# Second feed-forward up phase: blocks of one weight tile prepared during cross-attention, summing DMAs for the first seven-product tile, and a reordered plain pass

A Trainium2 kernel in Tile, reviewed for correctness before it was run.

## The reference

~~~python
import math
import jax, jax.numpy as jnp
from jax import lax
import numpy as np
D_MODEL = 1024
BATCH = 1
SEQ = 1024
DEPTH = 1
D_MIX = 2 * D_MODEL
ATTN_WIDTH = D_MIX // 2
SB_HEAD_DIM = 64
SB_HEADS = ATTN_WIDTH // SB_HEAD_DIM
SB_BLOCK = 128
SSD_WIDTH = D_MIX - ATTN_WIDTH
SSD_HEAD_DIM = 64
SSD_HEADS = SSD_WIDTH // SSD_HEAD_DIM
SSD_GROUPS = 2
SSD_STATE = 128
SSD_CONV_K = 4
SSD_CHUNK = 128
SSD_CONV_CH = SSD_WIDTH + 2 * SSD_GROUPS * SSD_STATE
IN_SPLITS = (ATTN_WIDTH, ATTN_WIDTH, ATTN_WIDTH, SSD_WIDTH, SSD_WIDTH,
             SSD_GROUPS * SSD_STATE, SSD_GROUPS * SSD_STATE, SSD_HEADS)
D_IN = sum(IN_SPLITS)
MEM_LEN = 256
XA_HEADS = 4
XA_HEAD_DIM = D_MODEL // XA_HEADS
D_FF = 2816
EPS = 1e-6
kernel_name = "hybrid_sb_ssd_macaron_layer"
def rmsnorm(x, g):
    x32 = x.astype(jnp.float32)
    y = x32 * lax.rsqrt(jnp.mean(x32 * x32, axis=-1, keepdims=True) + EPS)
    return (y * g.astype(jnp.float32)).astype(x.dtype)
def swiglu(h, w_gu, w_down):
    gu = h @ w_gu
    g, u = jnp.split(gu, 2, axis=-1)
    return (jax.nn.silu(g) * u) @ w_down
def stick_breaking_attention(q, k, v):
    b_, h_, s_, d_ = q.shape
    scale = 1.0 / math.sqrt(d_)
    outs = []
    for i in range(s_ // SB_BLOCK):
        t0, t1 = i * SB_BLOCK, (i + 1) * SB_BLOCK
        qb = q[:, :, t0:t1].astype(jnp.float32)
        kb = k[:, :, :t1].astype(jnp.float32)
        vb = v[:, :, :t1]
        z = jnp.einsum('bhtd,bhsd->bhts', qb, kb) * scale
        t_idx = t0 + jnp.arange(SB_BLOCK)
        s_idx = jnp.arange(t1)
        causal = s_idx[None, :] < t_idx[:, None]
        log_1mb = jnp.where(causal, jax.nn.log_sigmoid(-z), 0.0)
        suffix = lax.cumsum(log_1mb, axis=3, reverse=True) - log_1mb
        log_a = jnp.where(causal, jax.nn.log_sigmoid(z) + suffix, -jnp.inf)
        a = jnp.exp(log_a)
        outs.append(jnp.einsum('bhts,bhsd->bhtd', a, vb.astype(jnp.float32)))
    return jnp.concatenate(outs, axis=2).astype(v.dtype)
def ssd_chunked(xs, dt, a, bmat, cmat):
    b_, s_, h_, p_ = xs.shape
    L, G, N = SSD_CHUNK, SSD_GROUPS, SSD_STATE
    R = h_ // G
    nc = s_ // L
    x = (xs.astype(jnp.float32) * dt[..., None]).reshape(b_, nc, L, G, R, p_)
    adt = (dt * a).reshape(b_, nc, L, G, R).transpose(0, 3, 4, 1, 2)
    a_cs = jnp.cumsum(adt, axis=-1)
    bc = bmat.astype(jnp.float32).reshape(b_, nc, L, G, N)
    cc = cmat.astype(jnp.float32).reshape(b_, nc, L, G, N)
    tri = jnp.tril(jnp.ones((L, L), dtype=bool))
    diff = a_cs[..., :, None] - a_cs[..., None, :]
    lmat = jnp.exp(jnp.where(tri, diff, -jnp.inf))
    cb = jnp.einsum('bclgn,bcsgn->bcgls', cc, bc)
    y_diag = jnp.einsum('bcgls,bgrcls,bcsgrp->bclgrp', cb, lmat, x)
    decay_states = jnp.exp(a_cs[..., -1:] - a_cs)
    states = jnp.einsum('bclgn,bgrcl,bclgrp->bcgrpn', bc, decay_states, x)
    chunk_decay = jnp.exp(a_cs[..., -1])
    def step(h, inp):
        st, dec = inp
        return h * dec[..., None, None] + st, h
    h0 = jnp.zeros_like(states[:, 0])
    _, states_in = lax.scan(step, h0, (jnp.moveaxis(states, 1, 0),
                                       jnp.moveaxis(chunk_decay, -1, 0)))
    states_in = jnp.moveaxis(states_in, 0, 1)
    y_off = jnp.einsum('bclgn,bcgrpn,bgrcl->bclgrp', cc, states_in, jnp.exp(a_cs))
    return (y_diag + y_off).reshape(b_, s_, h_, p_)
def hybrid_mixer(u, w_in, conv_w, conv_b, dt_bias, a_log, d_skip,
                 ssd_norm_g, attn_norm_g, w_out):
    b_, s_, _ = u.shape
    proj = u @ w_in
    q, k, v, z, xs, bm, cm, dt_raw = jnp.split(proj, np.cumsum(IN_SPLITS)[:-1], axis=-1)
    def heads(t):
        return t.reshape(b_, s_, SB_HEADS, SB_HEAD_DIM).transpose(0, 2, 1, 3)
    o_att = stick_breaking_attention(heads(q), heads(k), heads(v))
    o_att = o_att.transpose(0, 2, 1, 3).reshape(b_, s_, ATTN_WIDTH)
    o_att = rmsnorm(o_att, attn_norm_g)
    xbc = jnp.concatenate([xs, bm, cm], axis=-1)
    xbc = lax.conv_general_dilated(
        xbc, conv_w.astype(xbc.dtype)[:, None, :], window_strides=(1,),
        padding=[(SSD_CONV_K - 1, 0)], dimension_numbers=('NWC', 'WIO', 'NWC'),
        feature_group_count=SSD_CONV_CH)
    xbc = jax.nn.silu(xbc + conv_b)
    xs, bm, cm = jnp.split(xbc, [SSD_WIDTH, SSD_WIDTH + SSD_GROUPS * SSD_STATE], axis=-1)
    xs = xs.reshape(b_, s_, SSD_HEADS, SSD_HEAD_DIM)
    bm = bm.reshape(b_, s_, SSD_GROUPS, SSD_STATE)
    cm = cm.reshape(b_, s_, SSD_GROUPS, SSD_STATE)
    dt = jax.nn.softplus(dt_raw.astype(jnp.float32) + dt_bias.astype(jnp.float32))
    a = -jnp.exp(a_log.astype(jnp.float32))
    y = ssd_chunked(xs, dt, a, bm, cm)
    y = y + d_skip.astype(jnp.float32)[:, None] * xs.astype(jnp.float32)
    y = y.reshape(b_, s_, SSD_WIDTH) * jax.nn.silu(z.astype(jnp.float32))
    y = rmsnorm(y.reshape(b_, s_, SSD_GROUPS, SSD_WIDTH // SSD_GROUPS),
                ssd_norm_g.reshape(SSD_GROUPS, SSD_WIDTH // SSD_GROUPS))
    o_ssd = y.reshape(b_, s_, SSD_WIDTH).astype(u.dtype)
    return jnp.concatenate([o_att, o_ssd], axis=-1) @ w_out
def memory_cross_attention(h, mem_n, wq, wkv, wo):
    b_, s_, _ = h.shape
    q = (h @ wq).reshape(b_, s_, XA_HEADS, XA_HEAD_DIM)
    kv = mem_n @ wkv
    k, v = jnp.split(kv, 2, axis=-1)
    k = k.reshape(b_, MEM_LEN, XA_HEADS, XA_HEAD_DIM)
    v = v.reshape(b_, MEM_LEN, XA_HEADS, XA_HEAD_DIM)
    sc = jnp.einsum('bshd,bmhd->bhsm', q.astype(jnp.float32), k.astype(jnp.float32))
    p = jax.nn.softmax(sc / math.sqrt(XA_HEAD_DIM), axis=-1)
    o = jnp.einsum('bhsm,bmhd->bshd', p, v.astype(jnp.float32)).astype(h.dtype)
    return o.reshape(b_, s_, D_MODEL) @ wo
def setup_inputs(seed: int = 0) -> dict:
    key = jax.random.key(seed)
    ks = iter(jax.random.split(key, 40))
    def w(shape, fan_in):
        return jax.random.normal(next(ks), (DEPTH,) + shape, jnp.float32) * fan_in ** -0.5
    def gain(n):
        return 1.0 + 0.02 * jax.random.normal(next(ks), (DEPTH, n), jnp.float32)
    x = jax.random.normal(next(ks), (BATCH, SEQ, D_MODEL), jnp.float32)
    mem = jax.random.normal(next(ks), (BATCH, MEM_LEN, D_MODEL), jnp.float32)
    dt0 = jnp.exp(jax.random.uniform(next(ks), (DEPTH, SSD_HEADS), jnp.float32,
                                     math.log(1e-3), math.log(1e-1)))
    dt_bias = dt0 + jnp.log(-jnp.expm1(-dt0))
    a_log = jnp.log(jax.random.uniform(next(ks), (DEPTH, SSD_HEADS), jnp.float32, 1.0, 16.0))
    return {
        "x": x, "mem": mem,
        "ffn1_pre_g": gain(D_MODEL),
        "ffn1_w_gu": w((D_MODEL, 2 * D_FF), D_MODEL),
        "ffn1_w_down": w((D_FF, D_MODEL), D_FF),
        "ffn1_post_g": gain(D_MODEL),
        "mix_pre_g": gain(D_MODEL),
        "w_in": w((D_MODEL, D_IN), D_MODEL),
        "conv_w": w((SSD_CONV_K, SSD_CONV_CH), SSD_CONV_K),
        "conv_b": 0.02 * jax.random.normal(next(ks), (DEPTH, SSD_CONV_CH), jnp.float32),
        "dt_bias": dt_bias,
        "a_log": a_log,
        "d_skip": 1.0 + 0.1 * jax.random.normal(next(ks), (DEPTH, SSD_HEADS), jnp.float32),
        "ssd_norm_g": gain(SSD_WIDTH),
        "attn_norm_g": gain(ATTN_WIDTH),
        "w_out": w((D_MIX, D_MODEL), D_MIX),
        "mix_post_g": gain(D_MODEL),
        "xa_pre_g": gain(D_MODEL),
        "mem_g": gain(D_MODEL),
        "xa_wq": w((D_MODEL, D_MODEL), D_MODEL),
        "xa_wkv": w((D_MODEL, 2 * D_MODEL), D_MODEL),
        "xa_wo": w((D_MODEL, D_MODEL), D_MODEL),
        "xa_post_g": gain(D_MODEL),
        "ffn2_pre_g": gain(D_MODEL),
        "ffn2_w_gu": w((D_MODEL, 2 * D_FF), D_MODEL),
        "ffn2_w_down": w((D_FF, D_MODEL), D_FF),
        "ffn2_post_g": gain(D_MODEL),
    }
def reference(x, mem, ffn1_pre_g, ffn1_w_gu, ffn1_w_down, ffn1_post_g,
              mix_pre_g, w_in, conv_w, conv_b, dt_bias, a_log, d_skip,
              ssd_norm_g, attn_norm_g, w_out, mix_post_g,
              xa_pre_g, mem_g, xa_wq, xa_wkv, xa_wo, xa_post_g,
              ffn2_pre_g, ffn2_w_gu, ffn2_w_down, ffn2_post_g):
    h = x
    for l in range(DEPTH):
        f = swiglu(rmsnorm(h, ffn1_pre_g[l]), ffn1_w_gu[l], ffn1_w_down[l])
        h = h + 0.5 * rmsnorm(f, ffn1_post_g[l])
        m = hybrid_mixer(rmsnorm(h, mix_pre_g[l]), w_in[l], conv_w[l], conv_b[l],
                         dt_bias[l], a_log[l], d_skip[l], ssd_norm_g[l],
                         attn_norm_g[l], w_out[l])
        h = h + rmsnorm(m, mix_post_g[l])
        c = memory_cross_attention(rmsnorm(h, xa_pre_g[l]), rmsnorm(mem, mem_g[l]),
                                   xa_wq[l], xa_wkv[l], xa_wo[l])
        h = h + rmsnorm(c, xa_post_g[l])
        f = swiglu(rmsnorm(h, ffn2_pre_g[l]), ffn2_w_gu[l], ffn2_w_down[l])
        h = h + 0.5 * rmsnorm(f, ffn2_post_g[l])
    return h
_drawn_inputs = setup_inputs
def setup_inputs(seed=0):
    import zlib
    import numpy as np
    out = dict(_drawn_inputs(seed))
    spreads = {}
    factors = {'ffn1_pre_g': 3.666,
     'ffn1_post_g': 5.249,
     'mix_pre_g': 3.197,
     'conv_b': 3.94,
     'ssd_norm_g': 5.686,
     'attn_norm_g': 5.826,
     'mix_post_g': 4.117,
     'xa_pre_g': 4.922,
     'mem_g': 3.336,
     'xa_post_g': 17.598,
     'ffn2_pre_g': 30.755,
     'ffn2_post_g': 45.034,
     'd_skip': 8.0}
    for name, (base, spread) in spreads.items():
        noise = np.random.default_rng([zlib.crc32(name.encode()), seed]).standard_normal(out[name].shape)
        drawn = base * np.exp(spread * noise) if base else spread * noise
        out[name] = __import__('jax').numpy.asarray(drawn.astype(out[name].dtype))
    for name, factor in factors.items():
        out[name] = (out[name] * factor).astype(out[name].dtype)
    return out
~~~

## The kernel before

This version passed the check below.

Parts that the change does not touch are left out, as marked.

~~~python
from contextlib import ExitStack, contextmanager
import numpy as np
import concourse.bacc as bacc
import concourse.bass as bass
import concourse.tile as tile
from concourse import mybir
from concourse.bass_utils import run_bass_kernel_spmd
F32 = mybir.dt.float32
F32R = mybir.dt.float32r
BF16 = mybir.dt.bfloat16
AF = mybir.ActivationFunctionType
ALU = mybir.AluOpType
AX = mybir.AxisListType
PSUM = bass.MemoryType.PSUM
P = 128
S = 1024
H = 512
KT = 8
D_MODEL = 1024
NFF = 22
PLAIN = 3
MIXED = 6
MEM = 256
EPS = 1e-6
PARAMS = [
# ... lines 26 to 30 left out
PCOL = {}
# ... lines 32 to 35 left out
NPAR = _c
NOSYNC = mybir.DependencyInfo(mybir.DependencyClass.NoSync, mybir.DependencyReason.DATA)
class Kern:
    def __init__(self, nc, tc, ap):
        self.nc, self.tc, self.ap = nc, tc, ap
        self.uid = 0
# ... lines 42 to 49 left out
        self.apart = False
    def nm(self, base):
        self.uid += 1
        return f"{base}_{self.uid}"
    def t(self, pool, shape, dt, tag, bufs=None):
        kw = {} if bufs is None else {"bufs": bufs}
        return pool.tile(shape, dt, tag=tag, name=self.nm(tag), **kw)
    @contextmanager
    def pools(self, tag, left, right):
        with ExitStack() as st:
            def pool(n, **kw):
                return st.enter_context(
                    self.tc.tile_pool(name=self.nm(tag + n), bufs=1, reuse_waits="tile", **kw)
                )
            yield [pool(n) for n in left] + [pool(n, side="right") for n in right] + [pool("ps", space=PSUM)]
    def place(self, pool, n):
        self.t(pool, [P, n // 4], F32, "place")
    def par(self, name, i=0, n=1):
        c, _ = PCOL[name]
        return self.params[:, c + i : c + i + n]
    def _after(self, ins, prev):
        self.tc.add_manual_dep(ins, prev.name, NOSYNC, reason="order on TensorE")
# ... lines 72 to 109 left out
    @contextmanager
    def pinned(self, at):
        self.floating = []
        yield
# ... lines 114 to 158 left out
    def split_once(self, key):
# ... lines 160 to 162 left out
        return self.wsrc(name, int(i))
    def prepare(self, tiles, sp, t0, step):
        nc = self.nc
        work, out = [], []
# ... lines 167 to 198 left out
    def wsrc(self, name, i):
        return self.ready[name, i] if (name, i) in self.ready else self.ap["w_" + name][i]
    def wstream(self, srcs, ahead=1, eng=None):
        q = []
        srcs = list(srcs)
# ... lines 204 to 219 left out
    def mm3(self, ps, pairs, first=True, last=True):
        n = len(pairs)
        for i, (wh, wl, xh, xl) in enumerate(pairs):
            self.mm(ps, wh, xh, first and i == 0, False)
            self.mm(ps, wh, xl, False, False)
            self.mm(ps, wl, xh, False, last and i == n - 1)
    def busy(self, ps, n, after=None):
        cols = 1
        for d in ps.shape[1:]:
# ... lines 229 to 333 left out
    def xl(self, hh, dt):
        return self.t(self.xp, [P, H], dt, f"xl{hh}", bufs=KT + 1)
    def resid(self, hh, step, start=0):
        h = self.h[hh]
        def one(d):
# ... lines 339 to 341 left out
    def post(self, hh, gname, r2, gnext=None, out=None, step=None, spread=True, pins=(23000, 28000), accs=None, tail=None, times=None, idle=0):
# ... lines 343 to 354 left out
        def apply(d):
            F = self.F[hh][d]
# ... lines 357 to 429 left out
    def rows_end(self, hh, out, bank):
# ... lines 431 to 447 left out
        def gain(tb, dh):
            F = self.F[hh][2 * tb + dh]
# ... lines 450 to 457 left out
        def finish(tb, xt, width):
            c = st[:, 0, tb : tb + 1]
            nc.vector.reciprocal(c, c)
            for c0 in range(0, D_MODEL, width):
                F = F_(tb, slice(c0, c0 + width))
# ... lines 463 to 485 left out
    def ffn1(self, wgu, wdn, gpre, gpost, gnext, begin):
# ... lines 487 to 491 left out
        with tc.tile_pool(name=self.nm("up"), bufs=1, reuse_waits="tile") as sp, \
                tc.tile_pool(name=self.nm("ub"), bufs=1, reuse_waits="tile") as sp2:
            self.up_phase(sp, sp2, wgu, gpre, act_d, bank, load, None, (3, 2, 3), rw, begin)
        f1 = st.enter_context(tc.tile_pool(name=self.nm("d1"), bufs=1, reuse_waits="tile", side="right"))
        with tc.tile_pool(name=self.nm("dl"), bufs=1, reuse_waits="tile") as sp, \
                tc.tile_pool(name=self.nm("d0"), bufs=1, reuse_waits="tile", side="right") as f0:
# ... lines 498 to 500 left out
    def ffn2(self, wgu, wdn, gpre, gpost, out):
        tc = self.tc
        with self.pools("f2", ["r"], []) as (rw, dnp):
# ... lines 504 to 509 left out
            with tc.tile_pool(name=self.nm("up"), bufs=1, reuse_waits="tile") as sp, \
                    tc.tile_pool(name=self.nm("ub"), bufs=1, reuse_waits="tile") as sp2:
                self.up_phase(sp, sp2, wgu, gpre, act_d, bank, load, plain, (4, 3, 4), between=lambda pool: self.weight_sums(pool, wdn, sums_d))
            with tc.tile_pool(name=self.nm("dl"), bufs=1, reuse_waits="tile") as sp, \
                    tc.tile_pool(name=self.nm("dr"), bufs=1, reuse_waits="tile", side="right") as fp:
# ... lines 515 to 517 left out
    def up_phase(self, sp, sp2, wgu, gpre, act_d, bank, load, plain, sizes, rw=None, begin=None, between=None):
        nc = self.nc
        NFT, NWC, NBLK = sizes
# ... lines 521 to 524 left out
        if begin:
# ... lines 526 to 528 left out
            for i in range(3):
                first.append(self.wtile(wgu[i]))
                begin(i)
                if i == 0:
                    self.busy(self.norm_bank(), 12)
        S = {n: [(x[:, 0], x[:, 1]) for x in v] for n, v in sums(F32R).items()}
        X = [[(self.XH[hh][k], self.XL[hh][k]) for k in range(KT)] for hh in range(2)]
# ... lines 536 to 538 left out
        def store(f, hh, t):
            o = act_d[f // 2][hh][:, f % 2, :]
            self.later.append((self.clock + 4500, lambda: self.kp(nc.scalar.dma_start(out=o, in_=t))))
        def scaled(t, src, hh):
            nc.vector.tensor_tensor(out=t, in0=src, in1=self.R[hh], op=ALU.mult)
            nc.scalar.activation(t, t, AF.Silu)
        tmp, odd = {}, [0]
        def tiles(n, src):
            if n in early:
                tmp[n] = self.t(rw, [P, 2, H], F32, "raw2", bufs=2)
            else:
                tmp[n] = self.t(sp2, [P, 2, H], F32, "blk", bufs=NBLK)
            for i, (hh, d) in enumerate(src):
                self.kp(nc.gpsimd.dma_start(out=tmp[n][:, i], in_=self.h[hh][d]))
        def scale(x, d):
            self.kp(nc.scalar.activation(x, x, AF.Copy, scale=self.par(gpre, d)))
        def combine(dst, x, d, y, op):
            if begin:
                odd[0] = 1 - odd[0]
                u = self.t(rw, [P, H], F32, ("bh", "bl")[odd[0]])
            else:
                u = self.t(sp, [P, H], F32, "wc", bufs=NWC)
            if d is None:
                self.kp(nc.vector.tensor_tensor(out=u, in0=x, in1=y, op=op))
            else:
# ... lines 564 to 569 left out
        def steps(k):
            a, d = (lambda i=i: tmp["ad", k][:, i] for i in range(2))
            b, c = (lambda i=i: tmp["bc", k][:, i] for i in range(2))
            return [
                lambda: (scale(a(), k), scale(d(), k + 4)),
                lambda: combine(S[1][k], a(), None, d(), ALU.add),
                lambda: combine(S[4][k], b(), k, a(), ALU.add),
                lambda: combine(S[5][k], c(), k + 4, d(), ALU.add),
                lambda: combine(B21[k], c(), k + 4, a(), ALU.subtract),
            ]
        def fetch(k):
            if begin and k == 0:
                self.kp(nc.gpsimd.tensor_copy(self.t(self.tp, [P, 4], F32, "cpost", bufs=2), self.XL[0][KT - 1].bitcast(F32)[:, 0:4]))
            tiles(("ad", k), [(0, k), (1, k + 4)])
            tiles(("bc", k), [(1, k), (0, k + 4)])
        def below(k):
            c, a = (tmp["ca", k][:, i] for i in range(2))
            scale(a, k)
            combine(B21[k], c, k + 4, a, ALU.subtract)
        def again(k):
            tiles(("bd", k), [(1, k), (1, k + 4)])
        def last(k):
            b, d = (tmp["bd", k][:, i] for i in range(2))
            scale(d, k + 4)
            combine(B12[k], b, k, d, ALU.subtract)
        def at(t, f, *args):
            self.later.append((t, lambda: f(*args)))
        def pieces(f):
            G, U = (load(wgu[2 * f + i], [P, KT, P]) for i in range(2))
            G0, G1, U0, U1 = G[:, 0:4], G[:, 4:8], U[:, 0:4], U[:, 4:8]
            work = [
                (G0, G1, ALU.add), (U1, None, None), (G0, U1, ALU.add), (U0, G0, ALU.subtract), (G0, None, None),
                (G1, U1, ALU.subtract), (U0, U1, ALU.add),
            ]
            if f == PLAIN and not begin:
                for n, tag, bufs in ((0, "ts", 1), (2, "tc", 2), (3, "tc", 2)):
                    a, b, op = work[n]
                    t = self.t(sp2, [P, 4, P], F32, tag, bufs=bufs)
                    nc.gpsimd.tensor_tensor(out=t, in0=a, in1=b, op=op)
                    work[n] = t, None, None
            yield
            for a, b, op in work:
                if b is not None:
                    t = self.t(sp, [P, 4, P], F32, "wc", bufs=NWC)
                    nc.gpsimd.tensor_tensor(out=t, in0=a, in1=b, op=op)
                    a = t
                n = self.nblk = (self.nblk + 1) % (6 + NBLK)
                if n < 6:
                    w = self.t(self.wp, [P, 2, 4, P], F32R, ("whi", "wlo")[n % 2], bufs=3)
                else:
                    w = self.t(sp2, [P, 2, 4, P], F32R, "blk", bufs=NBLK)
                self.split(w[:, 0], w[:, 1], a)
                yield w
        def blocks():
            cur = pieces(PLAIN)
            next(cur)
            yield
            for f in range(PLAIN, NFF):
                nxt = None
                for i in range(7):
                    w = next(cur)
                    if i == 0 and f + 1 < NFF:
                        nxt = pieces(f + 1)
                        next(nxt)
                    yield w
                cur = nxt
        ready = []
        def ahead(n):
            for w in Wb:
                if w is not None:
                    ready.append(w)
                if len(ready) >= n:
                    break
        def block():
            ahead(4)
            return ready.pop(0)
        def product(ps, x, more=False):
            w = block()
            self.more = more
            self.mm3(ps, [(w[:, 0, k, :], w[:, 1, k, :], *x[k]) for k in range(4)], not more, True)
            self.more = False
        def seven(f):
            t5, d = (self.t(self.tp, [P, H], F32, f"sq{i}") for i in range(2))
            a = bank()
            product(a, B22)
            with self.urgent():
                nc.scalar.copy(t5, a)
            b = bank()
            product(b, B21)
            with self.urgent():
                nc.vector.tensor_tensor(out=d, in0=b, in1=t5, op=ALU.subtract)
            c = bank()
            if f == PLAIN and not begin:
                self.busy(c, 14)
            product(c, S[1])
            e = es.pop() if es else self.t(sp, [P, H], F32, "e")
            with self.urgent():
                nc.vector.tensor_tensor(out=e, in0=d, in1=c, op=ALU.add)
            m6 = bank()
            product(m6, S[4])
            with self.urgent():
                nc.vector.tensor_tensor(out=e, in0=e, in1=m6, op=ALU.add)
            product(a, B12, True)
            t1 = ft()
            with self.urgent():
                scaled(t1, a, 1)
            with self.urgent():
                nc.vector.tensor_tensor(out=e, in0=e, in1=a, op=ALU.add)
            product(c, S[5], True)
            t0 = ft()
            with self.urgent():
                nc.vector.tensor_tensor(out=t0, in0=d, in1=c, op=ALU.add)
            scaled(t0, t0, 0)
            product(b, B11, True)
            with self.urgent():
                nc.vector.tensor_tensor(out=t0, in0=t0, in1=b, op=ALU.mult)
            with self.urgent():
                x, y = (b, e) if begin else (e, b)
                self.emptied = nc.vector.tensor_tensor(out=e, in0=x, in1=y, op=ALU.subtract).ins
            nc.gpsimd.tensor_tensor(out=t1, in0=t1, in1=e, op=ALU.mult)
            store(f, 0, t0)
            self.stored = nc.gpsimd.dma_start(out=act_d[f // 2][1][:, f % 2, :], in_=t1).ins
        self.nblk = -1
        Wb = blocks()
        t0, dt = (T0 + 12000, 6000) if begin else (T0 + 24000, 6500)
        early = [("ad", k) for k in range(4)] + [("ca", k) for k in range(2)] if begin else []
        for k in range(4):
            at(t0 + dt * k, fetch, k)
            for n, f in enumerate(steps(k)[: 4 if begin else 5]):
                at(t0 + dt * (k + 1) + 1500 * n, f)
        def gate(w, hh):
            t, ps = ft(), self.proj_now(w, hh)
            with self.urgent():
                scaled(t, ps, hh)
            return t
        def up(f, hh, t, w):
            ps = self.proj_now(w, hh)
            with self.urgent():
                if begin and hh:
                    nc.vector.scalar_tensor_tensor(out=t, in0=t, scalar=-1.0, in1=ps, op0=ALU.mult, op1=ALU.mult)
                else:
                    nc.vector.tensor_tensor(out=t, in0=t, in1=ps, op=ALU.mult)
            store(f, hh, t)
        if begin:
            ts = []
            for hh in range(2):
                up(0, hh, gate(first[0], hh), first[1])
                ts.append(gate(first[2], hh))
            self.prepare_all(rw)
            W = self.wstream([wgu[i] for i in range(3, 2 * PLAIN)])
            ws = []
            for k, t in enumerate((37000, 41000, 41500, 42000)):
                at(T0 + t, tiles, ("ca", k), [(0, k + 4), (0, k)])
            for hh in range(2):
                if hh:
                    for k, t in enumerate((400, 4000, 4500, 13500)):
                        at(self.clock + 1300 * k, below, k)
                        at(self.clock + t, again, k)
                        at(self.clock + (11500 + 1300 * k if k < 3 else 18000), last, k)
                t = ts[hh]
                for i in range(2 * PLAIN - 3):
                    if hh:
                        if i == 0:
                            at(self.clock + 3000, next, Wb)
                        else:
                            ahead(2 * i)
                    else:
                        ws.append(next(W))
                    if i % 2:
                        t = gate(ws[i], hh)
                    else:
                        up(1 + i // 2, hh, t, ws[i])
        else:
            between(sp2)
            for k, t in enumerate((51000, 52500, 57500, 58500)):
                at(T0 + t, again, k)
                at(T0 + 59500 + 1500 * k, last, k)
            W = self.wstream(plain + plain)
            for hh in range(2):
                for f in range(PLAIN):
                    t = gate(next(W), hh)
                    if hh and f == PLAIN - 1:
                        ahead(2)
                    up(f, hh, t, next(W))
                    if hh and f == 0:
                        at(self.clock + 1000, next, Wb)
        for f in range(PLAIN, NFF):
            seven(f)
        self.run_later(self.clock + 4600)
    def weight_sums(self, sp, wdn, sums_d):
        nc = self.nc
        T0 = self.clock
        def tiles():
            return [self.t(self.xp, [P, H], F32, f"xl{n}", bufs=KT + 1) for n in range(2)] + [
                self.t(sp, [P, H], F32, "ts"), self.t(self.tp, [P, H], F32, "dg", bufs=1)
            ]
        def chain(b):
            w, hi = [], {}
            def load():
                w.extend(tiles())
                for n, x in enumerate(w):
                    self.kp(nc.sync.dma_start(out=x, in_=wdn[b, n % 2, n // 2]))
            def add(n, x, y, op):
                self.kp(nc.vector.tensor_tensor(out=w[n], in0=w[x], in1=w[y], op=op))
            def high(n):
                hi[n] = self.t(sp, [P, H], F32R, "tc", bufs=2)
                self.kp(nc.scalar.copy(hi[n], w[n]))
            def low(n):
                self.kp(
                    nc.vector.tensor_tensor(
                        out=w[n].bitcast(F32R), in0=w[n], in1=hi[n].bitcast(F32), op=ALU.subtract
                    )
                )
            def store(n, i):
                for d, x in zip(sums_d[b][i], (hi.pop(n).bitcast(F32), w[n])):
                    self.kp(nc.sync.dma_start(out=d.bitcast(F32), in_=x))
            return [
                (0, load),
                (9000, lambda: (add(3, 3, 1, ALU.subtract), high(3))),
                (11000, lambda: (add(1, 1, 0, ALU.subtract), high(1))),
                (13000, lambda: (add(0, 3, 0, ALU.add), low(3))),
                (15000, lambda: (low(1), store(3, 2))),
                (17000, lambda: (high(0), add(2, 0, 2, ALU.subtract), store(1, 0))),
                (19000, lambda: (low(0), high(2))),
                (21000, lambda: (low(2), store(0, 1))),
                (23500, lambda: (store(2, 3), w.clear())),
            ]
        for b in range(NFF // 2):
            self.later += [(T0 + 116000 + 26000 * b + t, f) for t, f in chain(b)]
    def seven_tools(self, sp, rw, sums_d=None):
        nc = self.nc
        dx = [self.t(sp, [P, 2, H], F32R, "dx", bufs=2)]
        nblk, raws = [0], [0]
        def place():
            n = nblk[0] % 8
            nblk[0] += 1
            if n < 6:
                return self.t(self.wp, [P, 2, H], F32R, ("whi", "wlo")[n % 2], bufs=3)
            return dx.pop() if dx else self.t(sp, [P, 2, H], F32R, "dx", bufs=2)
        def load(*srcs):
            raws[0] += 1
            pool, tag = ((self.wp, "wraw"), (rw, "raw2"))[raws[0] // 2 % 2]
            raw = self.t(pool, [P, 2, H], F32, tag, bufs=2)
            for i, x in enumerate(srcs):
                if x is not None:
                    nc.sync.dma_start(out=raw[:, i], in_=x)
            return [raw[:, i] for i in range(len(srcs))]
        def parts(x, src):
            x = x[:, 0], x[:, 1]
            self.split(*x, src)
            return x
        def ready(b, n):
            x = place()
            for i in range(2):
                nc.sync.dma_start(out=x[:, i].bitcast(F32), in_=sums_d[b][n][i].bitcast(F32))
            return x[:, 0], x[:, 1]
        def add(o, x, y, op):
            return nc.vector.tensor_tensor(out=o, in0=x, in1=y, op=op)
        def taker(operands, ahead, fetch=None):
            order = [(p, b) for p in (1, 5, 2, 6, 3, 7, 4) for b in range(NFF // 2)]
            made, taken, got = [], [0], []
            def take(hold=None):
                taken[0] += 1
# ... lines 833 to 843 left out
        def banks(n):
            if n:
                return [self.t(self.dnp, [P, H], F32, "dn", bufs=4) for _ in range(4)]
            return [self.t(self.mmp, [P, H], F32, "mm") for _ in range(3)] + [self.t(self.msp, [P, H], F32, "ms", bufs=1)]
        def copy(o, ps):
            with self.urgent():
                nc.scalar.copy(o, ps)
# ... lines 851 to 854 left out
    def down_first(self, sp, rw, wdn, act_d, gpost, gnext):
        nc = self.nc
        NB = NFF // 2
# ... lines 858 to 929 left out
        F = [[self.F[hh][4 * dh : 4 * dh + 4] for dh in range(2)] for hh in range(2)]
# ... lines 931 to 995 left out
    def down_seven(self, sp, rw, wdn, act_d, sums_d, out):
        nc = self.nc
        NB = NFF // 2
# ... lines 999 to 1044 left out
        F = [[[self.F[hh][2 * tb + dh] for tb in range(4)] for dh in range(2)] for hh in range(2)]
# ... lines 1046 to 1111 left out
    def ssd(self, close):
        nc, ap = self.nc, self.ap
        with self.tc.tile_pool(name=self.nm("ssa"), bufs=1, reuse_waits="tile") as ep, ExitStack() as late:
# ... lines 1115 to 1229 left out
            def early(qd, c):
# ... lines 1231 to 1237 left out
                L = self.t(sp, [P, 4, P], F32, "L", bufs=2)
                nc.scalar.activation(L, seg, AF.Relu, scale=-1.0)
                nc.scalar.activation(L, L, AF.Exp, scale=-1.0)
                E = ed = None
                if c > 0:
                    es = self.t(pp, [P, 4, P], F32, "seg", bufs=2)
                    self.mm(es, side, rb, True, True)
                    E = self.t(sp, [P, 4, P], F32, "E", bufs=2)
# ... lines 1246 to 1257 left out
                M = self.t(sp, [P, 4, P], F32, "M", bufs=2)
# ... lines 1259 to 1319 left out
            def gates():
                while ready and ("z", ready[0]) in env:
# ... lines 1322 to 1326 left out
                    gate(qd)
            def gate(qd):
                xs, zs = env["x", qd], env["z", qd]
                silu(zs)
# ... lines 1331 to 1383 left out
            W = self.wstream(
# ... lines 1385 to 1422 left out
            for i, ti in enumerate((8, 10, 0, 1)):
                ps = held.pop(0) if held else self.proj_now(next(W), 1)
                if i == 0:
                    self.flush(1)
                    close()
                    sp = late.enter_context(self.tc.tile_pool(name=self.nm("ssb"), bufs=1, reuse_waits="tile", side="right"))
                    pp = late.enter_context(self.tc.tile_pool(name=self.nm("ssps"), bufs=1, reuse_waits="tile", space=PSUM))
# ... lines 1430 to 1459 left out
    def attention(self):
        nc, ap = self.nc, self.ap
        with self.pools("at", ["o", "a"], []) as (op, sp, pp):
# ... lines 1463 to 1478 left out
            W = self.wstream([self.wsrc("qkv", i) for i in range(24)])
# ... lines 1480 to 1500 left out
            def inproj(p):
                Q = [self.t(sp, [P, S], F32R, "q", bufs=3) for _ in range(2)]
                K = [self.t(sp, [P, S], F32R, "k", bufs=3) for _ in range(2)]
                V = [self.t(sp, [P, 8, P], F32R, "v", bufs=3) for _ in range(2)]
                QL = QLs[p % 2]
                T = self.t(sp, [P, 8 + S], F32, "vt", bufs=2)
# ... lines 1507 to 1583 left out
            def scores(p, a, c):
                Q, K, _, QL = (x[a] for x in heads[p][0:4])
                A = []
# ... lines 1587 to 1621 left out
            def transpose(p, a, c, A, jj):
# ... lines 1623 to 1635 left out
                def prod():
                    V = heads[p][2][a]
# ... lines 1638 to 1661 left out
            def units(p):
                for a in range(2):
                    for c in range(4):
                        A = yield from scores(p, a, c)
# ... lines 1666 to 1751 left out
    def mix_out(self):
        nc, ap = self.nc, self.ap
        with self.pools("mo", ["r", "a"], ["b"]) as (rp, sp, sp2, dnp):
            self.F = [self.F0, [self.t(self.fp, [P, H], F32, f"F1{d}") for d in range(KT)]]
            W = self.Wo
# ... lines 1757 to 1765 left out
            def load(kt, hh, tiles=None):
                raw = tiles[0] if tiles else self.t(sp, [P, H], F32, "oraw", bufs=8)
                if not tiles or kt == 7:
                    (nc.gpsimd if tiles else nc.sync).dma_start(out=raw, in_=self.mix_d[kt][:, hh * H : (hh + 1) * H])
                if kt < 8:
                    square(kt, raw)
# ... lines 1772 to 1776 left out
                else:
                    hi, lo = self.XH[1][kt % 8], self.t(sp2, [P, H], F32R, "slo", bufs=8)
                    if kt == 8:
                        self.place(sp2, 32)
                self.scaled_split(hi, lo, raw, self.par("ssd_norm_g" if kt >= 8 else "attn_norm_g", kt % 8))
                return hi, lo
            passes = [(hh, part) for hh in range(2) for part in (1, 0)]
            acts, R = {}, {}
            def prefetch(n, k):
                if n < 4:
                    hh, part = passes[n]
                    acts.setdefault(n, []).append(load(8 * part + k, hh))
            def norm_row(i, hh, at):
                with self.pinned(self.clock + at):
                    idle = 7 if (i, hh) == (2, 0) and not R.get(2) else 0
                    return self.rms_rows(self.norm_c[i][:, 4 * hh : 4 * hh + 4], (rp, f"rn{i}"), idle=idle, late=True)
            sets = [[self.t(sp, [P, H], dt, tag, bufs=8) for _ in range(8)] for tag, dt in (("ohi", F32R), ("olo", F32R))]
            self.oraw.append(self.t(sp, [P, H], F32, "oraw", bufs=8))
            turns = (0, 2, 3, 4, 5, 1, 6, 7), (1, 4, 5, 6, 7, 0, 2, 3)
            acts[1] = [load(k, 0, [self.oraw[k]] + [x[n[k]] for x, n in zip(sets, turns)]) for k in range(8)]
            self.resid(0, 5000, 12000)
            self.run_all(self.first)
            for n, (hh, part) in enumerate(passes):
                if n == 0:
                    continue
                X = acts.pop(n)
                if not part:
                    c = self.norm_c[2] = self.t(self.rp, [P, 4], F32, "ca", bufs=2)
                    with self.pinned(self.clock + 9000):
                        self.rms_cols([asum[-1:]], c)
                    R[2] = norm_row(2, 0, 13000)
                for d0 in range(0, 8, 2):
                    ws = [next(W), next(W)]
                    ps = {}
                    for kk in range(2):
                        for j in range(2):
                            if kk == 0 or part:
                                ps[j] = self.t(dnp, [P, H], F32, "dn", bufs=4)
                            for k in range(4 * kk, 4 * kk + 4):
                                wh, wl = ws[j]
                                self.mm3(
                                    ps[j], [(wh[:, k, :], wl[:, k, :], *X[k])],
                                    k == 0 or (part == 1 and k == 4), k == 7 or (part == 1 and k == 3),
                                )
                            if not part and kk == 0:
                                continue
                            first = part == 1 and kk == 0
                            self.mix_sum(self.F[hh][d0 + j], ps[j], R[0 if first else 1 if part else 2], first)
                    prefetch(n + 1, d0)
                    prefetch(n + 1, d0 + 1)
                if n == 1:
                    R.update({i: norm_row(i, 1, 500 + 1000 * i) for i in range(2)})
                if n == 1:
                    self.run_later(float("inf"))
                    self.post(0, "mix_post_g", None, "xa_pre_g", step=5000, spread=False, tail=(18000, 0))
                    self.resid(1, 5000, 17000)
                if n == 3:
                    self.flush(0)
                    self.post(1, "mix_post_g", None, "xa_pre_g", step=3000, spread=False, tail=(22000, 0))
    def xattn(self):
        nc = self.nc
        with self.pools("xf", ["a", "b"], []) as (sp, sp2, pp):
            wq = [f"q {i}" for i in range(8)]
            wo = [f"o {i}" for i in range(8)]
            W = self.wstream(wq + wq[0:4] + wo + wq[4:8] + wo)
            K, V, q, p, o = {}, {}, {}, {}, {0: [], 1: []}
            def load(d, s, tag, bufs, n):
                t = self.t(sp, [P, 4, MEM], F32R, tag, bufs=bufs)
                nc.gpsimd.dma_start(out=t, in_=self.kv_d[s % 4][n])
                d[s] = t[:, 0:2, :], t[:, 2:4, :]
            scale = []
            def qproj(s):
                hh = s // 4
                q[s] = []
                for i in range(2):
                    ps = yield from self.proj(next(W), hh)
                    hi = self.t(sp, [P, H], F32R, "qh", bufs=4)
                    lo = self.t(sp, [P, H], F32R, "ql", bufs=4)
                    with self.urgent():
                        self.split(hi, lo, ps)
                    q[s].append((hi, lo))
            def scores(s):
                KH, KL = K[s]
                p[s] = []
                if s % 4 == 0:
                    sc = self.t(self.rp, [P, 2, 4], F32, "sc")
                    scale[:] = sc[:, 0, :], sc[:, 1, :]
                    for x, f in zip(scale, (0.0625, -0.0625)):
                        nc.vector.tensor_scalar(out=x, in0=self.C[s // 4], scalar1=f, scalar2=None, op0=ALU.mult)
                for tb in range(4):
# ... lines 1867 to 1880 left out
            def values(s):
                VH, VL = V[s]
                if s == 0:
                    self.place(sp, 128)
                pT = [[self.t(sp, [P, H], F32R, f"pt{n}{m}", bufs=1) for m in range(2)] for n in range(2)]
                for tp in range(2):
# ... lines 1887 to 1895 left out
                for i in range(2):
                    ps = self.t(pp, [P, H], F32, "dn", bufs=3)
                    c = slice(i * P, (i + 1) * P)
                    self.mm3(ps, [(VH[:, m, c], VL[:, m, c], pT[0][m], pT[1][m]) for m in range(2)])
                    hi = self.t(sp if s % 4 < 2 else sp2, [P, H], F32R, "oh", bufs=4)
                    lo = self.t(sp if s % 4 < 2 else sp2, [P, H], F32R, "ol", bufs=4)
                    with self.urgent():
                        self.split(hi, lo, ps)
# ... lines 1904 to 1913 left out
                            gens.remove(x)
            def out_part(ps, w, hh, k0, k1):
                for k in range(k0, k1):
                    self.mm3(ps, [(w[0][:, k, :], w[1][:, k, :], *o[hh][k])], k == 0, k == 7)
                    yield
            def out_parts(k0, k1, n=2):
                for i in range(n):
                    yield from out_part(ps[i], ws[i], 1, k0, k1)
            def out_copy(ps, hh):
                F = self.t(self.fp, [P, H], F32, f"F1{len(self.F[hh])}")
                with self.urgent():
                    nc.scalar.copy(F, ps)
                self.F[hh].append(F)
            load(K, 0, "k", 2, 0)
            load(V, 0, "v", 1, 1)
            self.run_all(qproj(0))
            load(K, 1, "k", 2, 0)
            fill = qproj(1)
            for _ in range(6):
                next(fill)
            self.merge(scores(0), 3500, fill, 8300)
            for s in range(8):
                hh = s // 4
                if s == 2:
                    self.resid(0, 4000)
                if s == 4:
                    self.F[0] = []
                    for d in range(8):
                        ps = self.t(self.mmp, [P, H], F32, "mm")
                        self.run_all(out_part(ps, next(W), 0, 0, 8))
                        out_copy(ps, 0)
                    self.run_later(float("inf"))
                    self.post(0, "xa_post_g", None, "ffn2_pre_g", step=5000, times=(8000, 15500, 18500))
                if s + 2 < 8:
                    load(K, s + 2, "k", 2, 0)
                if s == 6:
                    self.resid(1, 4000)
                if s == 2:
                    self.run_later(self.posted)
                if s == 3:
                    self.flush(1)
                if s < 7:
                    step = zip_(values(s), scores(s + 1))
                    if s < 6:
                        fill = qproj(s + 2)
                        for _ in range(4):
                            next(fill)
                        self.merge(step, 6100, fill, 8300)
                    else:
                        self.F[1] = []
                        ws = [next(W) for _ in range(2)]
                        ps = [self.t(self.mmp, [P, H], F32, "mm") for _ in range(2)]
                        self.merge(step, 6100, out_parts(0, 4), 5200)
                    load(V, s + 1, "v", 1, 1)
            v = values(7)
            self.run_all(out_part(ps[0], ws[0], 1, 4, 6))
            next(v)
            next(v)
            self.run_all(out_part(ps[1], ws[1], 1, 4, 6))
            self.run_all(v)
            for d in range(8):
                if d < 2:
                    self.run_all(out_part(ps[d], ws[d], 1, 6, 8))
                    out_copy(ps[d], 1)
                else:
# ... lines 1979 to 1983 left out
    def run(self):
        nc, tc, ap = self.nc, self.tc, self.ap
        with tc.tile_pool(name="const", bufs=1) as cp, tc.tile_pool(name="state", bufs=1, reuse_waits="tile") as xp, \
                tc.tile_pool(name="rp", bufs=1) as rp, tc.tile_pool(name="tp", bufs=1) as tp, \
                tc.tile_pool(name="wp", bufs=1, reuse_waits="tile") as wp, \
                tc.tile_pool(name="mmp", bufs=3, space=PSUM) as mmp, \
                tc.tile_pool(name="msp", bufs=1, space=PSUM) as msp:
            self.rp, self.tp, self.mmp, self.msp = rp, tp, mmp, msp
            self.norm_pool = msp, 1
            self.t(tp, [P, 16], F32R, "cs", bufs=1)
            self.place(cp, 448)
            self.params = self.t(cp, [P, NPAR], F32, "params")
            nc.sync.dma_start(out=self.params, in_=ap["params"])
            self.XH = [[self.t(xp, [P, H], F32R, f"xh{hh}{d}") for d in range(KT)] for hh in range(2)]
            self.xp, self.wp = xp, wp
            self.XL = [[self.xl(hh, F32R) for d in range(KT)] for hh in range(2)]
            self.R, self.C = [None, None], [None, None]
# ... lines 2001 to 2004 left out
            self.onesr = self.t(cp, [P, P], F32R, "onesr")
            nc.gpsimd.memset(self.eps, EPS)
            nc.gpsimd.memset(self.ones, 1.0 / D_MODEL)
            nc.gpsimd.memset(self.ones512, 1.0 / 512.0)
            self.one = self.onesr.bitcast(F32)
# ... lines 2010 to 2022 left out
            def norm_x(hh, t1, t2):
# ... lines 2024 to 2026 left out
                self.pre(hh, accs, t1, t2)
            def begin(step):
                if step == 0:
                    load_x(0)
# ... lines 2031 to 2042 left out
            with tc.tile_pool(name="f", bufs=1, reuse_waits="tile", side="right") as self.fp:
# ... lines 2044 to 2072 left out
def _layout(inp):
# ... lines 2074 to 2077 left out
    for n, w in PARAMS:
# ... lines 2079 to 2085 left out
        elif n in ("dt_bias", "a_log"):
            par.append(np.tile(v[None, :], (P, 1)))
# ... lines 2088 to 2114 left out
def build(arrays):
    nc = bacc.Bacc("TRN2", target_bir_lowering=False, num_devices=1)
    ap = {
        n: nc.dram_tensor(f"in_{n}", v.shape, mybir.dt.from_np(v.dtype), kind="ExternalInput").ap()
        for n, v in arrays.items()
    }
    ap["out"] = [
        nc.dram_tensor(n, v, F32, kind="ExternalOutput").ap() for n, v in (("out_a", (H, D_MODEL)), ("out_b", (H, D_MODEL)))
# ... lines 2123 to 2133 left out
~~~

## The change

The change removes weight-preparation work from the start of the second feed-forward block, where TensorE previously had to be kept busy with filler matmuls. During cross-attention, once the first half's queries are projected, the idle `xh0*` tiles hold the weights of tile `PLAIN + 1`. Its seven sums are split into high and low parts there and stored in DRAM, and `pieces` later only loads them. For tile `PLAIN`, two sums come from accumulating DMAs and one from a delayed GpSimd add. The plain pass starts its second half with the weight pair still on chip, which saves two weight loads.

~~~diff
--- before.py
+++ after.py
@@ -593,32 +593,49 @@
             scale(d, k + 4)
             combine(B12[k], b, k, d, ALU.subtract)
         def at(t, f, *args):
             self.later.append((t, lambda: f(*args)))
+        def place():
+            n = self.nblk = (self.nblk + 1) % (6 + NBLK)
+            if n < 6:
+                return self.t(self.wp, [P, 2, 4, P], F32R, ("whi", "wlo")[n % 2], bufs=3)
+            return self.t(sp2, [P, 2, 4, P], F32R, "blk", bufs=NBLK)
         def pieces(f):
+            if f == PLAIN + 1 and not begin:
+                yield
+                for i in range(7):
+                    w = place()
+                    for k, x in enumerate(self.made[i]):
+                        nc.sync.dma_start(out=w[:, k].bitcast(F32), in_=x.bitcast(F32))
+                    yield w
+                return
             G, U = (load(wgu[2 * f + i], [P, KT, P]) for i in range(2))
             G0, G1, U0, U1 = G[:, 0:4], G[:, 4:8], U[:, 0:4], U[:, 4:8]
             work = [
                 (G0, G1, ALU.add), (U1, None, None), (G0, U1, ALU.add), (U0, G0, ALU.subtract), (G0, None, None),
                 (G1, U1, ALU.subtract), (U0, U1, ALU.add),
             ]
+            def sum_(t, x, n):
+                if x is None:
+                    a, b, op = work[n]
+                    self.kp(nc.gpsimd.tensor_tensor(out=t, in0=a, in1=b, op=op))
+                else:
+                    self.kp(nc.gpsimd.dma_start(out=t, in_=x, accum_op=ALU.add))
+                work[n] = t, None, None
             if f == PLAIN and not begin:
-                for n, tag, bufs in ((0, "ts", 1), (2, "tc", 2), (3, "tc", 2)):
-                    a, b, op = work[n]
-                    t = self.t(sp2, [P, 4, P], F32, tag, bufs=bufs)
-                    nc.gpsimd.tensor_tensor(out=t, in0=a, in1=b, op=op)
-                    work[n] = t, None, None
+                for n, tag, x, t in ((0, "ts", wgu[2 * f][:, 4:8], 4000), (2, "tc", wgu[2 * f + 1][:, 4:8], 4500), (3, "tc", None, 9500)):
+                    o = self.t(sp2, [P, 4, P], F32, tag, bufs=2 if n else 1)
+                    if x is not None:
+                        nc.sync.dma_start(out=o, in_=wgu[2 * f][:, 0:4])
+                    at(self.clock + t, sum_, o, x, n)
             yield
-            for a, b, op in work:
+            for n in range(7):
+                a, b, op = work[n]
                 if b is not None:
                     t = self.t(sp, [P, 4, P], F32, "wc", bufs=NWC)
                     nc.gpsimd.tensor_tensor(out=t, in0=a, in1=b, op=op)
                     a = t
-                n = self.nblk = (self.nblk + 1) % (6 + NBLK)
-                if n < 6:
-                    w = self.t(self.wp, [P, 2, 4, P], F32R, ("whi", "wlo")[n % 2], bufs=3)
-                else:
-                    w = self.t(sp2, [P, 2, 4, P], F32R, "blk", bufs=NBLK)
+                w = place()
                 self.split(w[:, 0], w[:, 1], a)
                 yield w
         def blocks():
             cur = pieces(PLAIN)
@@ -658,10 +675,8 @@
             product(b, B21)
             with self.urgent():
                 nc.vector.tensor_tensor(out=d, in0=b, in1=t5, op=ALU.subtract)
             c = bank()
-            if f == PLAIN and not begin:
-                self.busy(c, 14)
             product(c, S[1])
             e = es.pop() if es else self.t(sp, [P, H], F32, "e")
             with self.urgent():
                 nc.vector.tensor_tensor(out=e, in0=d, in1=c, op=ALU.add)
@@ -743,20 +758,57 @@
             between(sp2)
             for k, t in enumerate((51000, 52500, 57500, 58500)):
                 at(T0 + t, again, k)
                 at(T0 + 59500 + 1500 * k, last, k)
-            W = self.wstream(plain + plain)
+            W = self.wstream(plain + plain[0 : 2 * PLAIN - 2])
             for hh in range(2):
-                for f in range(PLAIN):
-                    t = gate(next(W), hh)
-                    if hh and f == PLAIN - 1:
+                for n in range(PLAIN):
+                    f = (n - hh) % PLAIN
+                    ws = ws if hh and n == 0 else [next(W)]
+                    if hh and n == 0:
+                        at(self.clock, next, Wb)
+                    t = gate(ws[0], hh)
+                    if hh and n == PLAIN - 1:
                         ahead(2)
-                    up(f, hh, t, next(W))
-                    if hh and f == 0:
-                        at(self.clock + 1000, next, Wb)
+                    if len(ws) < 2:
+                        ws.append(next(W))
+                    up(f, hh, t, ws[1])
         for f in range(PLAIN, NFF):
             seven(f)
         self.run_later(self.clock + 4600)
+    def prepare_blocks(self, hh, f, wgu, start, step):
+        nc = self.nc
+        x = [self.t(self.xp, [P, H], F32, f"xh{hh}{d}") for d in range(KT)]
+        G0, G1, U0, U1 = x[0:4]
+        made = [
+            tuple(self.tc.dram_tile([P, 4, P], F32R, name=self.nm(n)) for n in ("bhi", "blo")) for _ in range(7)
+        ]
+        self.made += made
+        def flat(src):
+            return src.rearrange("p a b -> p (a b)")
+        def load():
+            for i, t in enumerate((G0, G1, U0, U1)):
+                self.kp(nc.sync.dma_start(out=t, in_=flat(wgu[2 * f + i // 2][:, 4 * (i % 2) : 4 * (i % 2) + 4])))
+        def block(n, t, h, a, b, op):
+            if b is not None:
+                self.kp(nc.vector.tensor_tensor(out=t, in0=a, in1=b, op=op))
+            self.kp(nc.scalar.copy(h.bitcast(F32R), t))
+        def rest(n, t, h):
+            self.kp(nc.vector.tensor_tensor(out=t.bitcast(F32R), in0=t, in1=h, op=ALU.subtract))
+            for d, s in zip(made[n], (h, t)):
+                self.kp(nc.gpsimd.dma_start(out=flat(d).bitcast(F32), in_=s))
+        work = [
+            (0, x[4], x[5], G0, G1, ALU.add), (2, x[6], x[7], G0, U1, ALU.add), (3, x[4], x[5], U0, G0, ALU.subtract),
+            (5, x[6], x[7], G1, U1, ALU.subtract), (6, x[4], x[5], U0, U1, ALU.add),
+            (1, U1, x[7], None, None, None), (4, G0, x[5], None, None, None),
+        ]
+        q = [(0, load)]
+        for i, w in enumerate(work):
+            q += [(start + step * i, lambda w=w: block(*w)), (start + step * i + 1500, lambda w=w: rest(*w[0:3]))]
+        q.append((start + step * 6 + 1600, lambda: self.fresh(hh)))
+        self.later += [(self.clock + t, g) for t, g in q]
+    def fresh(self, hh):
+        self.XH[hh] = [self.t(self.xp, [P, H], F32R, f"xh{hh}{d}") for d in range(KT)]
     def weight_sums(self, sp, wdn, sums_d):
         nc = self.nc
         T0 = self.clock
         def tiles():
@@ -1833,9 +1885,9 @@
                 if n == 3:
                     self.flush(0)
                     self.post(1, "mix_post_g", None, "xa_pre_g", step=3000, spread=False, tail=(22000, 0))
     def xattn(self):
-        nc = self.nc
+        nc, ap = self.nc, self.ap
         with self.pools("xf", ["a", "b"], []) as (sp, sp2, pp):
             wq = [f"q {i}" for i in range(8)]
             wo = [f"o {i}" for i in range(8)]
             W = self.wstream(wq + wq[0:4] + wo + wq[4:8] + wo)
@@ -1931,10 +1983,13 @@
             fill = qproj(1)
             for _ in range(6):
                 next(fill)
             self.merge(scores(0), 3500, fill, 8300)
+            self.made = []
             for s in range(8):
                 hh = s // 4
+                if s == 2:
+                    self.prepare_blocks(hh, PLAIN + 1, ap["w_gu2"], 6000, 8000)
                 if s == 2:
                     self.resid(0, 4000)
                 if s == 4:
                     self.F[0] = []
~~~

## The check

The check is the build for the chip, then a run in the instruction-level simulator with its race detector on. The run must end, and the outputs must be finite and agree with the reference within bounds. The ways it can end:

A. it passes
B. a data race: two accesses to the same memory (SBUF, PSUM or DRAM) that nothing orders, a PSUM bank conflict among them
C. a semaphore race: a wait that different increments can meet, or an increment or clear that is not ordered with a wait and can change what the wait sees
D. deadlock or hang: instructions wait on each other for ever, whether the build finds the cycle, the simulator stops, or the run times out
E. NaN or inf turns up in an output or on the way
F. wrong values: finite, but they differ from the reference by more than the check allows
G. a read of memory that was never written or still holds another tile's data, or an access out of bounds
H. the build refuses the kernel: no space, an operand or instruction that the hardware rules do not allow, or a check of the builder such as low-precision accumulation
I. the chip stops the program with an error

## The review, before the run

**Reuse of the `xh0*` slots (most delicate).** `prepare_blocks(0, …)` allocates a second generation under tags `xh00`..`xh07`, one slot each.
- The old generation must have no later reader. Iteration `s` runs `qproj(s + 2)`, so `qproj(3)`, the last with `hh = 0`, belongs to s = 1. It must be complete before `scores(3)` in s = 2. From s = 2 the projections read `XH[1]`.
- `fresh` runs at 6000 + 48000 + 1600 = 55600, after the last `rest` at 55500. Anything still pending is drained by `run_later(float("inf"))` at s = 4, before `post(0, …, "ffn2_pre_g")` writes `self.XH[0]`.
- `up_phase` builds `X` from `self.XH` afterwards, so it sees the third generation. No slot cycle appears.
- The residue is hidden code: `busy`, `flush` or `post` might read `XH[0]` in that window. Nothing shown suggests it.

**Scratch inside `prepare_blocks`.** Pairs (x4,x5) and (x6,x7) alternate. In-place `rest` destroys U1 at i = 5, and U1 is last used as an operand at i = 4. It destroys G0 at i = 6, last used at i = 2. Reusing x5 or x7 while the earlier store is in flight is a tracked write-after-read.

**Order of the seven blocks.** `made[n]` holds 0 G0+G1, 1 U1, 2 G0+U1, 3 U0−G0, 4 G0, 5 G1−U1, 6 U0+U1. This equals `work` in `pieces`. Slices `wgu[2 * f + i // 2][:, 4 * (i % 2) …]` give G0, G1, U0, U1.

**Dtypes.** High parts are written through `h.bitcast(F32R)`, and low parts through `t.bitcast(F32R)`. All DMAs run F32 to F32 on bitcast views, as `weight_sums` and `ready` already do. No DMA casts on a hardware queue. Flattening [P,4,P] to [P,512] is contiguous.

**DRAM ordering.** GpSimd queue writes and sync queue reads go through tracked DRAM tiles. All writes are emitted before `ffn2`. `self.made` exists before use, and `begin` skips the branch.

**Accumulating DMA.** `sum_` issues it from GpSimd. The Trainium skill's "DMA: Bandwidth & Descriptors" page ties accumulation to the software queue, so the engine is legal. The earlier sync load of `o` is ordered by the write-after-write dependency, and the later split by read-after-write. G0+G1 and G0+U1 use the right slices. If a block is taken before its `sum_` has run, `work[n]` still holds the operands and the sum is computed directly, so the delay cannot make values wrong.

**Delayed `sum_` for n = 3.** It reads raw U0 and G0 at +9500. `ahead(2)` comes after five projections of about 24 × 216 ns, roughly 26 µs, so the raw tiles are still live.

**Weight slots (3 per tag).** The stream is w0..w9. w6 is prefetched when w5 is taken, so w4, w5, w6 fill the slots. In the second half, w4 and w5 are used first as `f = (0 − 1) % 3 = 2`. w7 is fetched only at the next `next(W)`, into w4's finished slot. w6..w9 are `plain[0:4]`, matching f = 0 and f = 1. At `ahead(2)`, w8 and w9 are live and blocks 0 and 1 take w7's `whi` and `wlo` slots.

**Block slots.** `place()` still advances seven times per tile. Block 6, the first in `blk`, comes at product 3, near T0 + 70 µs. `last(3)` at T0 + 64 µs has released the temporaries by then.

**Removed `busy`.** `product(c, S[1])` opens its own group in bank `c`. TensorE loses about 3 µs of filler. The last `weight_sums` step is near 399.5 µs, while the phase drains to about 412 µs, so every chain still finishes inside the pool. `ts` and `tc` are free long before 116 µs.

**Space.** Only existing SBUF tags are used. `bufs` values agree per tag.

**Least trust:** the `xh0*` generations against unseen readers, then the accumulating DMA form.

A 82%, B 2%, C 1%, D 4%, E 1%, F 3%, G 3%, H 4%, I 0%

Forecast: A

## The result

The version passed the check. It also gave the right result on a Trainium2 chip.

## Which parts matter

Each of these was run through the same check:

- the change without its part at lines 604 to 611 (from `if f == PLAIN and not begin:`) of the kernel before: passed the check
- the change without its part at lines 616 to 663 (from `n = self.nblk = (self.nblk + 1) % (6 + NBLK)`) of the kernel before: passed the check

## Why

Five places carried the risk, and the printed code accounts for each of them, apart from the hidden bodies named at the end of this section.

**The `xh0*` slots.** `prepare_blocks` takes a new tile under each of the tags `xh00` to `xh07`, which held the first half's queries' input.
- Old readers come first. `fill = qproj(s + 2)` with `hh = s // 4` inside `qproj` makes `qproj(3)`, filled at s = 1, the last reader of `XH[0]`. The call stands under `if s == 2:`.
- The next generation comes last. The final `rest` is queued at 6000 + 8000 × 6 + 1500 = 55500 and `fresh` at 55600. At s = 4, `self.run_later(float("inf"))` stands before `self.post(0, "xa_post_g", ...)`, so all of this is emitted before `post` writes the next input.
- Calling it one trip earlier would have queued the loads ahead of `qproj(3)`, which still needs the old bytes. Omitting `fresh` would have left `self.XH[0]` naming the old tiles, which `post` still writes. Neither was run.

**In-place splitting.** `rest` overwrites its source with the low part. In `work`, U1 and G0 are split only in the last two entries, after every sum that uses them. Moving `(1, U1, ...)` ahead of `(5, ..., G1, U1, ...)` would have subtracted a residue of U1, giving finite wrong values (not run). A scratch tile that is used again returns two entries later. The store in flight is then a tracked reader of the tile that is rewritten.

**The handover through DRAM.** `made[n]` is indexed by the same n as `work` in `pieces`, although the entries are computed in another order. The stores are emitted in cross-attention and the loads in `ffn2`, through tracked `dram_tile`s. Without the index n, the blocks would have met the wrong operands.

**The sums by DMA.** The sync load fills `o` with G0. `sum_` later adds G1 or U1 with `accum_op=ALU.add` from GpSimd, and the split reads `o` after that. These are tracked accesses of one tile. `work[n]` is replaced only inside `sum_`, so a block taken early would compute its own sum instead. The change without this part also passed, so correctness does not hang on it in either direction.

**The plain pass and its weights.** In the second half `f = (n - hh) % PLAIN` gives 2, 0, 1. The first trip keeps `ws`, the pair for f = 2. The stream then supplies `plain[0 : 2 * PLAIN - 2]`, the pairs for f = 0 and f = 1: six takes, then four. Keeping `ws` without rotating f would have applied the weights of f = 2 to f = 0.

`place()` keeps the old count modulo 6 + NBLK, and the seven loaded blocks of `PLAIN + 1` advance it like computed ones. The filler `self.busy(c, 14)` stood before `product(c, S[1])`, which opens its own group in `c`; the review puts the time lost with it at about 3 µs. The last `weight_sums` step is at 116000 + 26000 × 10 + 23500 = 399500 after its start, while the review's estimate of the phase's drain is about 412 µs. The change without the part that begins at `n = self.nblk` also passed.

The evidence does not isolate `prepare_blocks` or the reordered plain pass, since neither was run alone. The bodies of `merge`, `run_later`, `post`, `kp` and `wstream` are left out in whole or in part, so their part is inferred from their use and from the pass. Whether the version is faster is not shown.

## On a chip

The version also gave the right result on a Trainium2 chip, so the values are settled for that run. One rule of the chip bears on the accumulating DMA: the Trainium skill's page "DMA: Bandwidth & Descriptors" states that an accumulate reads its destination and writes it back later with nothing holding the bytes, so the accumulate has to wait for the earlier load to complete, and the split has to wait for the accumulate. Timing on the chip rests on nothing shown.

## The review in hindsight

The forecast of A was right. The step that the review called most delicate was counting the generations of `xh0*`: last reader `qproj(3)` at s = 1, last `rest` at 55500, `fresh` at 55600, full drain at s = 4 before `post`. The order of the in-place splits and the weight stream of ten takes were also counted rather than assumed.

One sentence speaks of values alone: "the delay cannot make values wrong". Falling back to the operands covers the block itself, and a late `sum_` would fill a tile that the block no longer reads, so the sentence holds. A `sum_` that ran after its block was taken would still issue its instruction, and for n = 3 that would read the raw U0 and G0 later. That is a question of how long the raw tiles keep their slots, which the fallback does not answer; the next paragraph of the review answers it with 9500 against about 26 µs.

## What to carry to other kernels

When idle tiles are borrowed for other data, find the last reader of the old contents and the first writer of the next ones in code order, and check that every delayed step is drained between the two. When a split overwrites its source, list every later sum that still needs that source. When a loop is rotated to keep a weight pair on chip, count the takes from the stream and match each to its index. For an accumulating DMA, find what makes it wait for the load that filled its destination; the skill's DMA page says the queue alone does not.
